# A change to a kernel

A Trainium2 kernel in Tile. Each change is traced through the code before it is run; then its result is given, and at the end why.

## The inputs

From the reference program:

~~~python
D_MODEL = 1024
BATCH = 1
SEQ = 512
DEPTH = 2
HEAD_DIM = 64
N_Q_HEADS = 8
N_KV_HEADS = 2
GQA_GROUP = N_Q_HEADS // N_KV_HEADS
WINDOW = 128
ROPE_THETA = 10000.0
RET_HEADS = 4
RET_QK_DIM = 128
RET_V_DIM = 2 * RET_QK_DIM
RET_CHUNK = 128
RET_THETA = 10000.0
D_FF = 4 * D_MODEL
EPS = 1e-6
ATT_Q = N_Q_HEADS * HEAD_DIM
ATT_KV = N_KV_HEADS * HEAD_DIM
RET_QK = RET_HEADS * RET_QK_DIM
RET_V = RET_HEADS * RET_V_DIM
SPLIT_SIZES = (ATT_Q, ATT_KV, ATT_KV, RET_QK, RET_QK, RET_V, RET_V, D_MODEL, D_MODEL)
W_IN = sum(SPLIT_SIZES)
SPLIT_POINTS = tuple(int(v) for v in np.cumsum(SPLIT_SIZES)[:-1])
kernel_name = "hybrid_swa_sink_retention_gated"
_drawn_inputs = setup_inputs
def setup_inputs(seed: int = 0) -> dict:
    key = jax.random.key(seed)
    ks = jax.random.split(key, 12)
    f32 = jnp.float32
    def nrm(k, shape, fan_in):
        return jax.random.normal(k, shape, f32) * (fan_in ** -0.5)
    return {
        "x": jax.random.normal(ks[0], (BATCH, SEQ, D_MODEL), f32),
        "g_mix": 1.0 + 0.05 * jax.random.normal(ks[1], (DEPTH, D_MODEL), f32),
        "w_in": nrm(ks[2], (DEPTH, D_MODEL, W_IN), D_MODEL),
        "sinks": 0.5 * jax.random.normal(ks[3], (DEPTH, N_Q_HEADS), f32),
        "w_a": nrm(ks[4], (DEPTH, ATT_Q, D_MODEL), ATT_Q),
        "w_b": nrm(ks[5], (DEPTH, RET_V, D_MODEL), RET_V),
        "w_out": nrm(ks[6], (DEPTH, D_MODEL, D_MODEL), D_MODEL),
        "g_mlp": 1.0 + 0.05 * jax.random.normal(ks[7], (DEPTH, D_MODEL), f32),
        "w_up": nrm(ks[8], (DEPTH, D_MODEL, D_FF), D_MODEL),
        "w_down": nrm(ks[9], (DEPTH, D_FF, D_MODEL), D_FF),
        "g_final": 1.0 + 0.05 * jax.random.normal(ks[10], (D_MODEL,), f32),
    }
def setup_inputs(seed=0):
    import zlib
    import numpy as np
    out = dict(_drawn_inputs(seed))
    spreads = {}
    factors = {'sinks': 7.584}
    for name, (base, spread) in spreads.items():
        noise = np.random.default_rng([zlib.crc32(name.encode()), seed]).standard_normal(out[name].shape)
        drawn = base * np.exp(spread * noise) if base else spread * noise
        out[name] = __import__('jax').numpy.asarray(drawn.astype(out[name].dtype))
    for name, factor in factors.items():
        out[name] = (out[name] * factor).astype(out[name].dtype)
    return out
~~~

## The kernel

This version passes the check below. Parts that the changes do not touch are left out, as marked.

~~~python
from contextlib import ExitStack
from functools import partial
import numpy as np
import concourse.bass as bass
import concourse.tile as tile
from concourse import mybir
from concourse._compat import with_exitstack
from concourse.masks import make_identity
F32 = mybir.dt.float32
F32R = mybir.dt.float32r
AF = mybir.ActivationFunctionType
ALU = mybir.AluOpType
AX = mybir.AxisListType
PSUM = bass.MemoryType.PSUM
P = 128
T = 512
D = 1024
KD = D // P
DEPTH = 2
NB = T // P
HEAD_DIM = 64
N_Q = 8
N_KV = 2
RET_HEADS = 4
RET_QK = 128
RET_V = 256
D_FF = 4096
EPS = 1e-6
MASKED = -3.0e38
O_Q = 0
O_K = O_Q + N_Q * HEAD_DIM
O_V = O_K + N_KV * HEAD_DIM
O_RQ = O_V + N_KV * HEAD_DIM
O_RK = O_RQ + RET_HEADS * RET_QK
O_RV = O_RK + RET_HEADS * RET_QK
O_RG = O_RV + RET_HEADS * RET_V
O_GA = O_RG + RET_HEADS * RET_V
O_GB = O_GA + D
N_IN = 46
UNIT = 1024
WARM = 10
PACE = 0.8
DEEP = 3
DELAY = 2
ASIDE = 48
FIRST_WIDE, LAST_WIDE = 6, 32
BETWEEN = (0, 2, 4, 5)
PARKED = (("w_b", 0), ("w_b", 2), ("w_out", 2), ("w_out", 4), ("w_out", 6))
H = T // 2
CROSSED = (0, 1, 4, 5, 2, 3, 6, 7)
def unit_order():
    def plain(name, *at):
        return [(name, i) for i in range(*at)]
    def pairs(src, *firsts):
        return [("pair", j, part, src) for j in firsts for part in range(4)]
    order = plain("w_in", 26) + plain("w_a", 4) + plain("w_in", 26, 46)
    order += pairs("w_b", 0, 2) + plain("w_b", 4, 8)
    order += plain("w_out", 2) + pairs("w_out", 2, 4, 6)
    for what, q, i in mlp_sequence():
        if what == "first":
            order += plain("w_up", 4)
        elif what == "pair":
            order += pairs("w_up", 8 * q + 2 * i)
        elif what == "down":
            order += plain("w_down", 8 * q + 2 * i, 8 * q + 2 * i + 2)
        else:
            order += plain("w_down", 8 * q, 8 * q + 8)
    return order
def mlp_sequence():
    seq = [("first", 0, 0), ("pair", 0, 2), ("pair", 0, 3)]
    for q in range(3):
        for i in range(4):
            seq += [("down", q, i), ("pair", q + 1, i)]
    return seq + [("last", 3, 0)]
def wide(chunk):
    return FIRST_WIDE <= chunk < LAST_WIDE
class Slots:
    def __init__(self, tiles):
        self.free = [[(t, i) for i in range(4)] for t in tiles]
    def one(self):
        part = [f for f in self.free if 0 < len(f) < 4]
        f = min(part, key=len) if part else next(f for f in self.free if f)
        return f.pop(0)
    def four(self):
        i = next(i for i, f in enumerate(self.free) if len(f) == 4)
        got, self.free[i] = self.free[i], []
        return got[0][0], got
    def give(self, *slots):
        for s in slots:
            own = [f for f in self.free if f and f[0][0] is s[0]]
            if own:
                own[0].append(s)
            else:
                next(f for f in self.free if not f).append(s)
def view(slot):
    return slot[0][:, slot[1], :]
@with_exitstack
def decoder(ctx, tc, xT, x_first, w_in, w_a, w_b, w_out, w_up, w_down, tables, decay, band, triangles, g_last, out):
    nc = tc.nc
    weights = {"w_in": w_in, "w_a": w_a, "w_b": w_b, "w_out": w_out, "w_up": w_up, "w_down": w_down}
    const = ctx.enter_context(tc.tile_pool(name="const", bufs=1))
    wpool = ctx.enter_context(tc.tile_pool(name="wpool", bufs=3))
    tmp = ctx.enter_context(tc.tile_pool(name="tmp", bufs=6))
    small = ctx.enter_context(tc.tile_pool(name="small", bufs=6))
    dram = ctx.enter_context(tc.tile_pool(name="dram", bufs=1, space=bass.MemoryType.DRAM))
    ps_mm = ctx.enter_context(tc.tile_pool(name="ps_mm", bufs=5, space=PSUM))
    ps_aux = ctx.enter_context(tc.tile_pool(name="ps_aux", bufs=3, space=PSUM))
    def f32(ap):
        return ap.bitcast(F32)
    def temp(name="t"):
        return tmp.tile([P, T], F32, tag="t", name=name)
    def big(name, dtype=F32):
        return tmp.tile([P, 2, T], dtype, tag="big", name=name, bufs=7)
    def bank(pool, name):
        return pool.tile([P, T], F32, tag=pool.name, name=name)
    n_gain, n_sink = 2 * DEPTH * KD, DEPTH * N_Q
    little_x = const.tile([P, P + KD * T], F32, name="x")
    gain = little_x[:, P - n_gain : P]
    sink = little_x[:, P - n_gain - n_sink : P - n_gain]
    eps, half, keep = (little_x[:, a : a + n] for a, n in ((0, 1), (8, N_KV), (16, P // 2)))
    keep = keep.bitcast(mybir.dt.uint8)
    x = little_x[:, P:].rearrange("p (k t) -> p k t", t=T)
    slots = Slots([const.tile([P, 4, T], F32R, name=f"r{i}") for i in range(14)])
    spill, aside = (dram.tile([P, KD, T], F32, name=n) for n in ("spill", "aside"))
    order = [(layer, *u) for layer in range(DEPTH) for u in unit_order()]
    raws, parts, homes = {}, {}, []
    state = {"next": 0, "loaded": 0, "split": 0}
    def halves(i):
        return (slice(0, UNIT // 2), slice(UNIT // 2, UNIT)) if i < 3 else (slice(0, UNIT),)
    last_low = []
    def raw_tile():
        return wpool.tile([P, UNIT], F32, tag="raw", name="raw")
    x_next = [1]
    def load_x():
        k = x_next[0]
        x_next[0] += 1
        nc.sync.dma_start(x[:, k, :], xT[:, k, :])
    def load_until(n):
        while state["loaded"] < min(n, len(order)):
            i = state["loaded"]
            layer, name, j = order[i][:3]
            if name == "pair":
                load_part(i)
            else:
                raws[i] = raw_tile()
                for at in halves(i):
                    queue = nc.scalar if i == 0 and at.start == 0 else nc.sync
                    queue.dma_start(raws[i][:, at], weights[name][layer, j][:, at])
                    if i < 3:
                        load_x()
            state["loaded"] += 1
    LEFT, RIGHT = slice(0, UNIT // 2), slice(UNIT // 2, UNIT)
    park = {at: dram.tile([P, 4, T], F32, name="park_%s_%d" % at) for at in PARKED}
    def is_parked(i):
        return order[i][1] == "pair" and (order[i][4], order[i][2]) in park
    def load_part(i):
        layer, _, j, part, src = order[i]
        one, two = (weights[src][layer, j + a] for a in range(2))
        if is_parked(i):
            sums = park[src, j]
            raws[i] = raw_tile()
            sides = ((one[:, LEFT], sums[:, 0, :]), (sums[:, 1, :], one[:, RIGHT]), (sums[:, 2, :], sums[:, 3, :]), (two[:, LEFT],))
            for side, part_of in zip((LEFT, RIGHT), sides[part]):
                nc.sync.dma_start(raws[i][:, side], part_of)
            return
        if part == 0:
            raws[i] = raw_tile()
            nc.sync.dma_start(raws[i][:, LEFT], one[:, LEFT])
            raws[i + 3] = raw_tile()
            nc.sync.dma_start(raws[i + 3], two)
        elif part == 1:
            raws[i] = big("raw2").rearrange("p a t -> p (a t)")
            nc.sync.dma_start(raws[i][:, RIGHT], one[:, RIGHT])
    def raws_ahead(layer, src, j):
        two = [big("ahead").rearrange("p a t -> p (a t)") for _ in range(2)]
        for b, w in enumerate(two):
            nc.sync.dma_start(w, weights[src][layer, j + b])
        return two
    def sums_ahead(src, j, two):
        w1, w2 = two
        s1 = temp("ahead1")
        nc.vector.tensor_tensor(s1, w2[:, RIGHT], w2[:, LEFT], ALU.add)
        nc.vector.tensor_tensor(w2[:, RIGHT], w1[:, LEFT], w2[:, RIGHT], ALU.subtract)
        nc.vector.tensor_tensor(w1[:, LEFT], s1, w1[:, LEFT], ALU.subtract)
        nc.vector.tensor_tensor(w1[:, RIGHT], w1[:, RIGHT], w1[:, LEFT], ALU.subtract)
        for n, part in enumerate((s1, w1[:, LEFT], w2[:, RIGHT], w1[:, RIGHT])):
            nc.sync.dma_start(park[src, j][:, n, :], part)
    def add_part(i):
        part = order[i][3]
        if part == 0:
            w2 = raws[i + 3]
            nc.vector.tensor_tensor(raws[i][:, RIGHT], w2[:, RIGHT], w2[:, LEFT], ALU.add)
        elif part == 1:
            w1 = raws[i - 1]
            nc.vector.tensor_tensor(raws[i][:, LEFT], w1[:, RIGHT], w1[:, LEFT], ALU.subtract)
        elif part == 2:
            raws[i] = big("raw3").rearrange("p a t -> p (a t)")
            w1, w2, z2 = raws[i - 2], raws[i + 1], raws[i - 1]
            nc.vector.tensor_tensor(raws[i][:, LEFT], w1[:, LEFT], w2[:, RIGHT], ALU.subtract)
            nc.vector.tensor_tensor(raws[i][:, RIGHT], z2[:, RIGHT], z2[:, LEFT], ALU.subtract)
    def split_until(n):
        while state["split"] < min(n, len(order)):
            i = state["split"]
            load_until(i + 3)
            paired = order[i][1] == "pair"
            if paired and not is_parked(i):
                add_part(i)
            raw = raws[i]
            if homes and i >= len(order) - len(homes):
                home = homes[len(order) - 1 - i]
                hi, lo = (home[:, 2 * a : 2 * a + 2, :].rearrange("p a t -> p (a t)") for a in range(2))
            else:
                first = (ASIDE, ASIDE) if paired else (0, 0)
                if paired and order[i][4] == "w_up" and wide(order[i][2]):
                    first = (ASIDE, 0)
                hi, lo = (
                    wpool.tile([P, UNIT + P], F32R, tag=n, name=n)[:, a : a + UNIT] for n, a in zip(("hi", "lo"), first)
                )
            for at in (LEFT,) if paired and order[i][3] == 3 else halves(i):
                if i == 0 and at.start == 0:
                    nc.vector.tensor_copy(hi[:, at], raw[:, at])
                else:
                    nc.scalar.activation(hi[:, at], raw[:, at], AF.Copy)
                last_low[:] = [nc.vector.tensor_tensor(lo[:, at], raw[:, at], f32(hi[:, at]), ALU.subtract).ins]
            raws.pop(i - 3 if paired and not is_parked(i) else i, None)
            parts[i] = (hi, lo)
            state["split"] += 1
    def unit(name, layer):
        i = state["next"]
        assert order[i][:2] == (layer, name), (order[i], layer, name)
        state["next"] += 1
        split_until(i + 3)
        return parts.pop(i)
    nc.sync.dma_start(little_x[:, P - n_gain - n_sink : P + T], x_first)
    load_until(3)
    load_x()
    ones = const.tile([P, P], F32R, name="ones")
    nc.vector.memset(f32(ones), 1.0)
    nc.scalar.activation(eps, f32(ones)[:, 0:1], AF.Sqrt)
    nc.scalar.activation(eps, f32(ones)[:, 0:1], AF.Copy, scale=EPS)
    warm = bank(ps_aux, "warm")
    for _ in range(WARM):
        nc.tensor.matmul(warm.rearrange("p (a b) -> p a b", b=P), ones, ones.unsqueeze(1).broadcast_to([P, 4, P]), start=True, stop=True)
    mask = const.tile([P, 2 * P], F32, name="mask")
    nc.sync.dma_start(mask, band)
    nc.sync.dma_start(keep, triangles)
    ident = const.tile([P, P], F32, name="ident")
    make_identity(nc, ident)
# ... lines 249 to 253 left out
    def products(ps, pairs, start, stop, resume=False):
        n = len(pairs)
        for i, ((ah, al), (bh, bl)) in enumerate(pairs):
            more = {"skip_group_check": True} if resume else {}
            nc.tensor.matmul(ps, ah, bh, start=start and i == 0, stop=False, **more)
            nc.tensor.matmul(ps, ah, bl, start=False, stop=False, **more)
            nc.tensor.matmul(ps, al, bh, start=False, stop=stop and i == n - 1, **more)
    def split(hi, lo, src, scale=None):
        if scale is None:
            nc.scalar.activation(hi, src, AF.Copy)
            nc.vector.tensor_tensor(lo, src, f32(hi), ALU.subtract)
        else:
            nc.scalar.activation(hi, src, AF.Copy, scale=scale)
            nc.vector.scalar_tensor_tensor(lo, src, scale, f32(hi), ALU.mult, ALU.subtract)
    xs, x_homes = [], []
    def new_input():
        x_homes[:] = [slots.four() for _ in range(KD // 2)]
        xs[:] = [(x_homes[k // 2][0][:, k % 2, :], x_homes[k // 2][0][:, 2 + k % 2, :]) for k in range(KD)]
    def old_input():
        for t in x_homes:
            slots.give(*t[1])
    background = []
    credit = [0.0]
    def advance(rate=1.0):
        credit[0] += rate
        while credit[0] >= 1.0:
            credit[0] -= 1.0
            while background:
                try:
                    next(background[0])
                    break
                except StopIteration:
                    background.pop(0)
    def drain():
        while background:
            advance()
    def chunk(name, layer, moving, evacuate, rate=1.0):
        hi, lo = unit(name, layer)
        n = len(moving)
        ps = bank(ps_mm, "mm")
        pairs = [((hi[:, k * P : (k + 1) * P], lo[:, k * P : (k + 1) * P]), moving[k]) for k in range(n)]
        advance(rate)
        products(ps, pairs[: n // 2], True, False)
        advance(rate)
        products(ps, pairs[n // 2 :], False, True)
        evacuate(ps)
    def group(name, layer, moving, evacuates, meanwhile=None):
        banks = [bank(ps_mm, "mm") for _ in range(4)]
        for u in range(4):
            hi, lo = unit(name, layer)
            for j in range(2):
                k = 2 * u + j
                for c, ps in enumerate(banks):
                    cols = slice(j * T + c * P, j * T + (c + 1) * P)
                    products(ps, [((hi[:, cols], lo[:, cols]), moving[k])], k == 0, k == KD - 1)
            if meanwhile and u in meanwhile:
                meanwhile[u]()
        return [partial(evacuate, ps) for ps, evacuate in zip(banks, evacuates)]
    def all_of(steps):
        for step in steps:
            step()
    def two_chunks(name, layer, moving, evacuates):
        banks = [bank(ps_mm, "mm") for _ in range(2)]
        for u in range(2):
            hi, lo = unit(name, layer)
            for j in range(4):
                k = 4 * u + j
                for c, ps in enumerate(banks):
                    cols = slice((2 * j + c) * P, (2 * j + c + 1) * P)
                    products(ps, [((hi[:, cols], lo[:, cols]), moving[k])], k == 0, k == KD - 1)
        for ps, evacuate in zip(banks, evacuates):
            evacuate(ps)
    def square_sum(acc, src, first):
        if first:
            nc.scalar.activation(acc, src, AF.Square)
        else:
            sq = temp("sq")
            nc.scalar.activation(sq, src, AF.Square)
            nc.vector.tensor_tensor(acc, acc, sq, ALU.add)
    def sum_parts(acc, folded=True):
        sh = tmp.tile([P, T], F32R, tag="sh", name="sh", bufs=1)
        if folded:
            upper, lower = slice(0, P // 2), slice(P // 2, P)
            rest = temp("rest")[upper, :]
            nc.scalar.activation(rest, acc[lower, :], AF.Copy)
            nc.vector.tensor_tensor(rest, rest, acc[upper, :], ALU.add)
            split(sh[upper, :], sh[lower, :], rest)
            return [sh]
        sl = tmp.tile([P, T], F32R, tag="sl", name="sl", bufs=1)
        split(sh, sl, acc)
        return [sh, sl]
    def inverse_rms_apart(both, n, dest):
        ps = bank(ps_aux, "ssq")
        for i, part in enumerate(both):
            nc.tensor.matmul(ps, ones, part, start=i == 0, stop=i == len(both) - 1)
        own = temp("own")[:, :P]
        for b in range(NB):
            rows, cols = slice(32 * b, 32 * b + 32), slice(b * P, (b + 1) * P)
            nc.scalar.activation(own[rows, :], ps[rows, cols], AF.Sqrt, bias=eps[rows, :], scale=1.0 / n)
        nc.vector.reciprocal(own, own)
        row = dram.tile([NB, P], F32, tag="row", name="row", bufs=2)
        nc.sync.dma_start(row, own[0 : P : P // NB, :])
        nc.sync.dma_start(dest, row.rearrange("b t -> (b t)").unsqueeze(0).broadcast_to([P, T]))
    def inverse_rms_halved(both, n, dest):
        ps = bank(ps_aux, "ssq")
        for i, part in enumerate(both):
            nc.tensor.matmul(ps, ones, part, start=i == 0, stop=i == len(both) - 1)
        own = temp("own")[:, : T // 2]
        sides = [(slice(a * P // 2, (a + 1) * P // 2), slice(a * T // 2, (a + 1) * T // 2)) for a in range(2)]
        for rows, cols in sides:
            nc.scalar.activation(own[rows, :], ps[rows, cols], AF.Sqrt, bias=eps[rows, :], scale=1.0 / n)
        nc.vector.reciprocal(own, own)
        for rows, cols in sides:
            for there, _ in sides:
                nc.scalar.activation(dest[there, cols], own[rows, :], AF.Copy)
    def inverse_rms(both, n, dest):
        ps = bank(ps_aux, "ssq")
        for i, part in enumerate(both):
            nc.tensor.matmul(ps, ones, part, start=i == 0, stop=i == len(both) - 1)
        nc.scalar.activation(dest, ps, AF.Sqrt, bias=eps, scale=1.0 / n)
        nc.vector.reciprocal(dest, dest)
    acc_of = {}
    def scaled_input(k, which):
        split(*xs[k], x[:, k, :], gain[:, which * KD + k : which * KD + k + 1])
    def squared_input(k, which):
        if k == 0:
            acc_of[which] = tmp.tile([P, T], F32, tag="acc", name="acc", bufs=1)
        square_sum(acc_of[which], x[:, k, :], k == 0)
    class Rms:
        def __init__(self, which, folded):
            self.which, self.folded = which, folded
        def prepare(self):
            self.parts = sum_parts(acc_of.pop(self.which), self.folded)
        def finish(self):
            self.value = tmp.tile([P, T], F32, tag="rstd", name="rstd", bufs=2)
            (inverse_rms if self.folded else inverse_rms_halved)(self.parts, D, self.value)
    def end(layer, uT):
        homes.extend(slots.four()[0] for _ in range(4))
# ... lines 392 to 396 left out
        sums = [small.tile([P, 8], F32, tag="st", name="st") for _ in range(NB)]
        def turned(f, b, at=slice(0, T)):
            pt = bank(ps_aux, "xT")[:, : at.stop - at.start]
            for i, c in enumerate(range(at.start // P, at.stop // P)):
                nc.tensor.transpose(pt[:, i * P : (i + 1) * P], x[:, 4 * f + c, b * P : (b + 1) * P], ident)
            return pt
        def multiply(ps, k, b, weights, start, stop, resume=False, at=slice(0, T)):
            hi, lo = weights
            cols, rows = slice((k % 2) * T + at.start, (k % 2) * T + at.stop), slice(b * P, (b + 1) * P)
            products(ps, [(tuple(m[:, rows] for m in uT[k]), (hi[:, cols], lo[:, cols]))], start, stop, resume)
# ... lines 407 to 416 left out
        H = T // 2
        steps = [(b, at) for b in range(NB) for at in ((slice(0, T),) if b < NB - 1 else (slice(0, H), slice(H, T)))]
        def seeded(b, at):
            ps = bank(ps_mm, "mm")[:, : at.stop - at.start]
            nc.scalar.activation(ps, turned(1, b, at), AF.Copy)
            return ps
        units = [unit("w_down", layer) for _ in range(4)]
        ahead = seeded(*steps[0])
        for b, ps in enumerate(banks):
            so_far = sums[b][:, 0:1]
# ... lines 427 to 430 left out
        for i, (b, at) in enumerate(steps):
            ps = ahead
            if i + 1 < len(steps):
                ahead = seeded(*steps[i + 1])
            for k in range(KD):
                multiply(ps, k, b, units[k // 2], False, False, True, at)
# ... lines 437 to 454 left out
    def layer_body(layer):
        g_mix, g_mlp = 2 * layer, 2 * layer + 1
        rms_mix, rms_mlp = Rms(g_mix, True), Rms(g_mlp, False)
        def rstd():
            return rms_mix.value
        def forms_home():
            t = slots.four()
            form = t[0].rearrange("p a (b t) -> p (a b) t", t=H).rearrange("p (j k s) t -> p j k s t", k=2, s=2)
            return t, form
# ... lines 464 to 467 left out
            def parts_of_forms(j):
                t = by_form[2 * (j // 2) + ks // 2]
                return [t[:, :, :, s, :] for s in range(2)]
# ... lines 471 to 476 left out
        def scaled_pair(ks, which):
            b = [big("xg") for _ in range(2)]
            for part, g in ((0, ks), (1, ks + 4)):
                for i in range(2):
                    col = which * KD + g + i
                    nc.scalar.activation(b[part][:, i, :], x[:, g + i, :], AF.Copy, scale=gain[:, col : col + 1])
            return b
        def form_of(by_form):
            return lambda j: [by_form[2 * (j // 2) + k // 2][:, j % 2, k % 2, :, :] for k in range(4)]
        def block(half, tokens):
            at = slice(tokens * H, tokens * H + H)
            return [x_homes[k // 2][0][:, k % 2 :: 2, at] for k in range(4 * half, 4 * half + 4)]
        FIRST, SECOND = slice(0, H), slice(H, T)
        def narrow_pair(pool, step, form, block, put):
            def multiply(ps, weights, left, moving, start=True):
                hi, lo = weights
                cols = [slice((0 if left else 4 * P) + k * P, (0 if left else 4 * P) + (k + 1) * P) for k in range(4)]
                pairs = [((hi[:, c], lo[:, c]), m if isinstance(m, tuple) else (m[:, 0, :], m[:, 1, :])) for c, m in zip(cols, moving)]
                products(ps, pairs, start, True, not start)
# ... lines 496 to 522 left out
        def scaled_tables(i):
            raw, t = big("rawtab"), big("tab")
            nc.sync.dma_start(raw, tables[:, 2 * i : 2 * i + 2, :])
            nc.vector.tensor_tensor(t, raw, rstd().unsqueeze(1).broadcast_to([P, 2, T]), ALU.mult)
            return [t[:, j, :] for j in range(2)]
        def rotate(ps, tabs, early=False):
            a, b = temp("rot"), temp("rot2")
            nc.scalar.activation(b[0:64, :], ps[64:128, :], AF.Copy)
            nc.scalar.activation(b[64:128, :], ps[0:64, :], AF.Copy)
            if early:
                nc.scalar.activation(a, ps, AF.Copy)
            nc.vector.tensor_tensor(a, a if early else ps, tabs[0], ALU.mult)
            nc.vector.tensor_tensor(b, b, tabs[1], ALU.mult)
            nc.vector.tensor_tensor(a, a, b, ALU.add)
            return a
# ... lines 538 to 545 left out
        rcol = small.tile([P, NB], F32, tag="rcol", name="rcol", bufs=2)
        def stats():
            rms_mix.finish()
            attn_tabs.extend(scaled_tables(0))
        def squares():
            for k in range(KD):
                squared_input(k, g_mix)
        def stats_first():
            rms_mix.prepare()
            stats()
        def rstd_columns():
            for b in range(NB):
                own = temp("sm")[:, :P]
                nc.vector.tensor_tensor_reduce(
                    own, rstd()[:, b * P : (b + 1) * P], ident, 1.0, 0.0, ALU.mult, ALU.add, rcol[:, b : b + 1]
                )
        def beside(g, stack, src):
            for s in range(2):
                own, other = 64 * s + 32 * g, 64 * s + 32 - 32 * g
                nc.sync.dma_start(f32(stack)[other : other + 32, :], f32(src)[own : own + 32, :])
        def put_k(ps):
            r = rotate(ps, attn_tabs, layer == 0)
            lo = big("klo")[:, 0, :]
            for g in range(N_KV):
                nc.scalar.activation(kh[g], r, AF.Copy)
            nc.vector.tensor_tensor(lo, r, f32(kh[0]), ALU.subtract)
            for g in range(N_KV):
                nc.vector.tensor_scalar(kl[g], lo, half[:, g : g + 1], None, ALU.mult)
                beside(g, kh[g], kh[g])
        def put_v(ps):
            r = big("v")[:, 0, :]
            if layer == 0:
                nc.scalar.activation(r, ps, AF.Copy)
            nc.vector.tensor_tensor(r, r if layer == 0 else ps, rstd(), ALU.mult)
            v_box.append(r)
        def turn_v():
            r = v_box.pop()
            pt = bank(ps_aux, "vT")
            for b in range(NB):
                nc.tensor.transpose(pt[:, b * P : (b + 1) * P], r[:, b * P : (b + 1) * P], ident)
            for g in range(N_KV):
                own, other = slice(64 * g, 64 * g + 64), slice(64 - 64 * g, 128 - 64 * g)
                src = pt.rearrange("p (b e) -> p b e", e=P)[:, :, own]
                both = v_both[g].rearrange("p (b e) -> p b e", e=P)
                high = v_high[g].rearrange("p (b e) -> p b e", e=P)
                split(both[:, :, own], both[:, :, other], src)
                nc.scalar.activation(high[:, :, own], src, AF.Copy)
        qlo = []
        def put_q(c):
            def put(ps):
                r = rotate(ps, attn_tabs, layer == 0 and c < 2)
                if c % 2 == 0:
                    qlo[:] = [big("qlo")]
                lo = qlo[0][:, c % 2, :]
                for g in range(N_KV):
                    nc.scalar.activation(q_s[g][:, c, :], r, AF.Copy)
                nc.vector.tensor_tensor(lo, r, f32(q_s[0][:, c, :]), ALU.subtract)
                for g in range(N_KV):
                    beside(g, q_s[g][:, c, :], lo)
            return put
# ... lines 606 to 617 left out
        def attention():
# ... lines 619 to 657 left out
            for n in range(NB):
# ... lines 659 to 661 left out
                for c in range(4):
# ... lines 663 to 682 left out
                    st = small.tile([P, 8], F32, tag="st", name="st")
# ... lines 684 to 726 left out
        def gate(dest):
            def put(ps):
                nc.vector.tensor_tensor(dest, ps, rstd(), ALU.mult)
                nc.scalar.activation(dest, dest, AF.Sigmoid)
            return put
        mixed = [x[:, c, :] for c in range(KD)]
        def put_gate(c):
            def put(ps):
                nc.vector.tensor_tensor(mixed[c], ps, rstd(), ALU.mult)
            return put
# ... lines 737 to 740 left out
        def put_ret(box, h):
            def put(ps):
                if not ret_tabs:
                    ret_tabs.extend(scaled_tables(1))
                hi, lo = slots.one(), slots.one()
                split(view(hi), view(lo), rotate(ps, ret_tabs))
                box[h] = (hi, lo)
            return put
        def qk(h, rate=1.0, between=lambda: None):
            chunk("w_in", layer, xs, put_ret(rk, h), rate)
            between()
            chunk("w_in", layer, xs, put_ret(rq, h), rate)
        rv = {}
        def values(pair, between=lambda: None):
            banks = [bank(ps_mm, "rv") for _ in range(NB)]
            for u in range(4):
                hi, lo = unit("w_in", layer)
                for j in range(2):
                    k = 2 * u + j
                    cols = slice(j * T, (j + 1) * T)
                    for b, ps in enumerate(banks):
                        at = slice(b * P, (b + 1) * P)
                        products(
                            ps, [(tuple(m[:, at] for m in xs[k]), (hi[:, cols], lo[:, cols]))], k == 0, k == KD - 1
                        )
                    advance()
                if u % 2 == 0:
                    between()
            for b, ps in enumerate(banks):
                hi, lo = slots.one(), slots.one()
                split(view(hi), view(lo), ps, rcol[:, b : b + 1])
                rv[pair, b] = (hi, lo)
        rg, rg_next, rg_tiles = {}, {}, {}
        def put_rg(i):
            def put(ps):
                if i % 2 == 0:
                    two = rg_tiles[i // 2] = big("z")
                    rg[i], rg_next[i + 1] = two[:, 0, :], two[:, 1, :]
                else:
                    rg[i] = rg_next.pop(i)
                nc.vector.tensor_tensor(rg[i], ps, rstd(), ALU.mult)
                if i >= 4:
                    silu(i)
            return put
        def silu(i):
            s = temp("sig")
            nc.scalar.activation(s, rg[i], AF.Sigmoid)
            nc.vector.tensor_tensor(rg[i], rg[i], s, ALU.mult)
        ret = {}
        def at(both, part, j):
            if j == NB - 1:
                return view(both[0][2])[:, T // 2 + part * P : T // 2 + (part + 1) * P]
            return view(both[part][j])[:, : T - j * P]
        class Head:
            def __init__(self, h):
                self.h = h
            def scores(self, js):
                h = self.h
                if js[0] == 0:
                    self.dm = tmp.tile([P, T], F32, tag="acc", name="dm", bufs=1)
                    nc.sync.dma_start(self.dm, decay[:, h, :])
                    self.s = [[slots.one() for _ in range(3)] for _ in range(2)]
                (qh_, ql_), (kh_, kl_) = ([view(s) for s in box[h]] for box in (rq, rk))
                for j in js:
                    n = T - j * P
                    ps = bank(ps_aux, "ret")
                    rows = slice(j * P, (j + 1) * P)
                    s = temp("s")
                    (tile_h, at_h), (tile_l, at_l) = rq[h]
                    if j == NB - 1 and tile_h is tile_l and at_l > at_h:
                        both = tile_h[:, at_h : at_l + 1 : at_l - at_h, j * P :]
                        nc.tensor.matmul(ps[:, : 2 * P], kh_[:, rows], both, start=True, stop=True)
                        nc.tensor.matmul(
                            ps[:, :P], kl_[:, rows], qh_[:, j * P :], start=False, stop=True, skip_group_check=True
                        )
                        nc.scalar.activation(s[:, :P], ps[:, P : 2 * P], AF.Copy)
                        nc.vector.tensor_tensor(s[:, :P], s[:, :P], ps[:, :P], ALU.add)
                        nc.vector.tensor_tensor(s[:, :P], s[:, :P], self.dm[:, :P], ALU.mult)
                    else:
                        pairs = [((kh_[:, rows], kl_[:, rows]), (qh_[:, j * P :], ql_[:, j * P :]))]
                        products(ps[:, :n], pairs, True, True)
                        nc.vector.tensor_tensor(s[:, :n], ps[:, :n], self.dm[:, :n], ALU.mult)
                    split(at(self.s, 0, j), at(self.s, 1, j), s[:, :n])
                if js[-1] == NB - 1:
                    slots.give(*rq.pop(h), *rk.pop(h))
                    self.rr, self.sq = [], []
            def outputs(self, e):
                h = self.h
                ps = bank(ps_aux, "r")
                cols = slice((h % 2) * RET_V + e * P, (h % 2) * RET_V + (e + 1) * P)
                for j in range(NB):
                    vhi, vlo = (view(s) for s in rv[h // 2, j])
                    parts = [at(self.s, part, j) for part in range(2)]
                    if j < NB - 1:
                        products(ps[:, j * P :], [((vhi[:, cols], vlo[:, cols]), parts)], j == 0, j == NB - 2)
                last = bank(ps_aux, "last")
                both = view(self.s[0][2])[:, T // 2 :]
                nc.tensor.matmul(last[:, : 2 * P], vhi[:, cols], both, start=True, stop=True)
                nc.tensor.matmul(last[:, :P], vlo[:, cols], both[:, :P], start=False, stop=True, skip_group_check=True)
                if e == 0:
                    self.both = big("rr")
                r = self.both[:, e, :]
                nc.scalar.activation(r, ps, AF.Copy)
                for a in range(2):
                    nc.vector.tensor_tensor(r[:, T - P :], r[:, T - P :], last[:, a * P : (a + 1) * P], ALU.add)
                q = temp("sq")
                nc.scalar.activation(q, r, AF.Square)
                self.rr.append(r)
                self.sq.append(q)
                if e == 1:
                    slots.give(*self.s[0], *self.s[1])
                    if h % 2:
                        for j in range(NB):
                            slots.give(*rv.pop((h // 2, j)))
                    nc.vector.tensor_tensor(q, self.sq[0], q, ALU.add)
                    self.parts = sum_parts(q)
            def norm(self):
                self.inv = temp("inv")
                (inverse_rms if self.h == 3 else inverse_rms_apart)(self.parts, RET_V, self.inv)
            def finish(self):
                h = self.h
                for e in range(2):
                    z = rg.pop(2 * h + e)
                    nc.vector.tensor_tensor(z, z, self.inv, ALU.mult)
                    nc.vector.tensor_tensor(z, self.rr[e], z, ALU.mult)
                    hi, lo = slots.one(), slots.one()
                    split(view(hi), view(lo), z)
                    ret[2 * h + e] = (hi, lo)
        def retention(pair):
            two = [Head(2 * pair), Head(2 * pair + 1)]
            for head in two:
                for js in ((0, 1), (2, 3)):
                    head.scores(js)
                    yield
            two[0].outputs(0)
            yield
            two[0].outputs(1)
            yield
            two[1].outputs(0)
            yield
            yield
            two[0].norm()
            yield
            two[1].outputs(1)
            yield
            yield
            yield
            two[1].norm()
            yield
            yield
            while 4 * pair + 3 not in rg:
                yield
            for head in two:
                head.finish()
                yield
            for i in (pair, pair + 2):
                homes_r[i] = forms_home()
                by_form_r[i] = homes_r[i][1]
            sum_input(by_form_r, [rg_tiles[2 * pair], rg_tiles[2 * pair + 1]], 2 * pair)
        homes_r, by_form_r = [None] * 4, [None] * 4
        qk(0, PACE)
        for i in range(4):
            chunk("w_in", layer, xs, put_rg(i), PACE)
        drain()
        rstd_columns()
        with tc.issue_after(last_exp[0]):
            for hs in (slice(0, T // 2), slice(T // 2, T)):
                nc.scalar.activation(x[:, :, hs], x[:, :, hs], AF.Sigmoid)
            for i in range(4):
                silu(i)
        to_load, to_sum = [(layer, *at) for at in PARKED], []
        def load_ahead():
            if to_load:
                to_sum.append((*to_load[0][1:], raws_ahead(*to_load.pop(0))))
        def ahead():
            if to_sum:
                with tc.issue_after(last_low[0]):
                    sums_ahead(*to_sum.pop(0))
            load_ahead()
        load_ahead()
        load_ahead()
        qk(1)
        values(0, ahead)
        aT = [(a_h[:, c, :], a_l[:, c, :]) for c in range(4)]
        for u in range(4):
            hi, lo = unit("w_a", layer)
            for j in range(2):
                c = 2 * u + j
                ps = bank(ps_mm, "mm")
                pairs = []
                for k in range(4):
                    cols = slice(k * 256 + j * P, k * 256 + (j + 1) * P)
                    pairs.append(((hi[:, cols], lo[:, cols]), aT[k]))
                products(ps, pairs, True, True)
                nc.vector.tensor_tensor(mixed[c], mixed[c], ps, ALU.mult)
            if u % 2 == 0:
                ahead()
        for t in a_t:
            slots.give(*t[1])
        background.append(retention(0))
        qk(2, between=ahead)
        qk(3)
        values(1)
        drain()
        background.append(retention(1))
        for i in range(4, 8):
            chunk("w_in", layer, xs, put_rg(i), 1.25)
        gates, gate_tiles, fresh = [], [], []
        def put_aside(c):
            def put(ps):
                if c % 2 == 0:
                    fresh[:] = [big("gb")]
                gate(fresh[0][:, c % 2, :])(ps)
                if c % 2:
                    nc.sync.dma_start(aside[:, c - 1 : c + 1, :], fresh[0])
            return put
        for c in range(KD):
            chunk("w_in", layer, xs, put_aside(c), 1.25)
        drain()
        old_input()
        def gate_tile():
            c = len(gates)
            two = big("gate")
            nc.sync.dma_start(two, aside[:, c : c + 2, :])
            gate_tiles.append(two)
            gates.extend(two[:, j, :] for j in range(2))
        ms = {}
        def split_mixed(c, m):
            hi, lo = slots.one(), slots.one()
            split(view(hi), view(lo), m)
            ms[CROSSED[c]] = (hi, lo)
        def put_mixed(c):
            def put(ps):
                m = gates[c]
                nc.vector.tensor_tensor(m, ps, m, ALU.mult)
                nc.vector.tensor_tensor(m, m, mixed[CROSSED[c]], ALU.add)
                split_mixed(c, m)
            return put
        rT = [tuple(view(s) for s in ret[k]) for k in range(KD)]
        delayed = []
        def delayed_step():
            turn = iter(range(6))
            def step(ins):
                now = next(turn)
                if now in (2, 4) and delayed:
                    with tc.issue_after(ins):
                        delayed.pop(0)()
            return step
        def mixed_pair(c):
            gate_tile()
            two, own = gate_tiles[c // 2], CROSSED[c]
            def put(i, at, src, z):
                return nc.vector.tensor_tensor(two[:, i, at], two[:, i, at], src, ALU.mult)
            narrow_pair(ps_aux if c == 0 else ps_mm, delayed_step(), form_of(by_form_r), block_r, put)
            nc.vector.tensor_tensor(two, two, x[:, own : own + 2, :], ALU.add)
            delayed.extend(partial(split_mixed, c + i, gates[c + i]) for i in range(2))
        def block_r(half, tokens):
            at = slice(tokens * H, tokens * H + H)
            return [tuple(m[:, at] for m in rT[CROSSED[k]]) for k in range(4 * half, 4 * half + 4)]
        for c in (0, 2):
            mixed_pair(c)
        all_of(delayed)
        delayed.clear()
        for t, _ in homes_r:
            slots.give(*t[1])
        homes_m = [forms_home(), None, forms_home(), None]
        by_form_m = [h and h[1] for h in homes_m]
        sum_input(by_form_m, gate_tiles[:2], 0)
        for c in range(4, KD):
            if c % 2 == 0:
                gate_tile()
            chunk("w_b", layer, rT, put_mixed(c))
        for k in range(KD):
            slots.give(*ret.pop(k))
        homes_m[1::2] = [forms_home() for _ in range(2)]
        by_form_m[:] = [h[1] for h in homes_m]
        sum_input(by_form_m, gate_tiles[2:], 2)
        source = xT if layer == 0 else spill
        for c in range(KD):
            nc.sync.dma_start(x[:, c, :], source[:, c, :])
        new_input()
        def next_input(c):
            scaled_input(c, g_mlp)
            squared_input(c, g_mlp)
        def put_x(c):
            def put(ps):
                nc.vector.tensor_tensor(x[:, c, :], x[:, c, :], ps, ALU.add)
                delayed.append(partial(next_input, c))
            return put
        def add_to_x(c):
            def put(i, at, src, z):
                own = x[:, c + i, at] if isinstance(i, int) else x[:, c : c + 2, at]
                return nc.vector.tensor_tensor(own, own, src, ALU.add)
            return put
        mT = [tuple(view(s) for s in ms[k]) for k in range(KD)]
        def block_m(half, tokens):
            at = slice(tokens * H, tokens * H + H)
            return [tuple(m[:, at] for m in mT[k]) for k in range(4 * half, 4 * half + 4)]
        two_chunks("w_out", layer, [mT[k] for k in CROSSED], [put_x(c) for c in range(2)])
        for c in range(2, KD, 2):
            pool = ps_mm if c == 4 else ps_aux
            narrow_pair(pool, delayed_step(), form_of(by_form_m), block_m, add_to_x(c))
            delayed.extend(partial(next_input, c + i) for i in range(2))
        all_of(delayed)
        for k in range(KD):
            slots.give(*ms.pop(k))
        for t, _ in homes_m:
            slots.give(*t[1])
        def positive(i, at, src, z):
            factor = rms_mlp.value[:, at]
            if not isinstance(i, int):
                factor = factor.unsqueeze(1).broadcast_to([P, 2, H])
            return nc.vector.scalar_tensor_tensor(z[:, i, at], src, 0.0, factor, ALU.max, ALU.mult)
        homes_x = [forms_home() for _ in range(4)]
        by_form = [h[1] for h in homes_x]
        form = form_of(by_form)
        up = [[] for _ in range(4)]
        up_slots = [[] for _ in range(4)]
        def put_up(ps):
            t = temp("up")
            nc.vector.scalar_tensor_tensor(t, ps, 0.0, rms_mlp.value, ALU.max, ALU.mult)
            nc.scalar.activation(t, t, AF.Square)
            hi, lo = slots.one(), slots.one()
            split(view(hi), view(lo), t)
            up[0].append((view(hi), view(lo)))
            up_slots[0].extend((hi, lo))
        def up_home():
            if any(len(f) == 4 for f in slots.free):
                t, own = slots.four()
                return t[:, 0:2, :], t[:, 2:4, :], own
            return big("uhi", F32R), big("ulo", F32R), []
        def wide_pair(first, close, pool, step):
            def multiply(ps, weights, left, moving, start=True):
                hi, lo = weights
                more = {} if start else {"skip_group_check": True}
                both = ps.rearrange("p (s t) -> p s t", t=H)
                for k, m in enumerate(moving):
                    c = slice((0 if left else 4 * P) + k * P, (0 if left else 4 * P) + (k + 1) * P)
                    nc.tensor.matmul(both, hi[:, c], m, start=start and k == 0, stop=False, **more)
                    nc.tensor.matmul(ps[:, :H], lo[:, c], m[:, 0, :], start=False, stop=k == 3 and start, **more)
            def join(dest, ps):
                side = temp("side")[:, :H]
                nc.scalar.activation(side, ps[:, H:], AF.Copy)
                nc.vector.tensor_tensor(dest, ps[:, :H], side, ALU.add)
            def join_copied(dest, ps, u):
                nc.vector.tensor_tensor(u[:, :H], u[:, :H], u[:, H:], ALU.add)
                nc.vector.tensor_tensor(u[:, :H], u[:, :H], ps[:, H:], ALU.add)
                nc.vector.tensor_tensor(dest, ps[:, :H], u[:, :H], ALU.add)
            b, a, e = (bank(pool, "mm") for _ in range(3))
            eu, bu, z = temp("eu"), temp("bu"), big("z")
            part = unit("pair", layer)
            multiply(a, part, True, block(0, 0))
            if first:
                nc.tensor.matmul(b, part[0][:, :P], xs[0][0], start=True, stop=True)
            ins = nc.vector.tensor_copy(b, a).ins if close else nc.scalar.activation(b, a, AF.Copy).ins
            step(ins)
            multiply(e, part, False, form(0))
            ins = nc.scalar.activation(eu, e, AF.Copy).ins
            step(ins)
            part = unit("pair", layer)
            multiply(b, part, True, form(1), False)
            ins = nc.scalar.activation(bu, b, AF.Copy).ins
            step(ins)
            multiply(a, part, False, block(1, 0), False)
            join(z[:, 0, :H], a)
            step(ins)
            part = unit("pair", layer)
            multiply(b, part, True, form(2), False)
            join_copied(z[:, 1, H:], b, eu)
            step(ins)
            multiply(e, part, False, block(1, 1), False)
            join_copied(z[:, 0, H:], e, bu)
            step(ins)
            part = unit("pair", layer)
            multiply(b, part, True, form(3), False)
            for half in (1, 0):
                at = slice(half * H, half * H + H)
                if half == 0:
                    join(z[:, 1, at], b)
                factor = rms_mlp.value[:, at].unsqueeze(1).broadcast_to([P, 2, H])
                nc.vector.scalar_tensor_tensor(z[:, :, at], z[:, :, at], 0.0, factor, ALU.max, ALU.mult)
            return z
        def pair(q, i, late):
            c = 8 * q + 2 * i
            pool = ps_aux if i % 2 == 0 else ps_mm
            turn = iter(range(7))
            def step(ins):
                now = next(turn)
                while late and now == BETWEEN[4 - len(late)]:
                    with tc.issue_after(ins), tc.issue_after(last_low[0]):
                        late.pop(0)()
            z = wide_pair(c == FIRST_WIDE + 2, i == 0 and q > 1, pool, step) if wide(c) else narrow_pair(pool, step, form, block, positive)
            all_of(late)
            late.clear()
            hi, lo, own = up_home()
            for i in range(2):
                nc.scalar.activation(z[:, i, :], z[:, i, :], AF.Square)
                split(hi[:, i, :], lo[:, i, :], z[:, i, :])
                up[q].append((hi[:, i, :], lo[:, i, :]))
            up_slots[q].extend(own)
        def put_down(c, last=False):
            def put(ps):
                nc.vector.tensor_tensor(x[:, c, :], x[:, c, :], ps, ALU.add)
                if last:
                    scaled_input(c, g_mix + 2)
                    squared_input(c, g_mix + 2)
                    nc.sync.dma_start(spill[:, c, :], x[:, c, :])
            return put
        def first_hooks():
            def at1():
                rms_mlp.finish()
                sum_input(by_form, scaled_pair(2, g_mlp), 2)
            return {0: lambda: (rms_mlp.prepare(), sum_input(by_form, scaled_pair(0, g_mlp), 0)), 1: at1}
        for what, q, i in mlp_sequence():
            if what == "first":
                late = group("w_up", layer, xs, [put_up] * 4, first_hooks())
            elif what == "pair":
                pair(q, i, late)
# ... lines 1159 to 1185 left out
def _by_chunk(w, cols):
    return w[:, cols].reshape(-1, P, len(cols)).transpose(1, 0, 2)
def _units_group(w, cols):
    t = _by_chunk(w, cols)
    return [t[:, 2 * u : 2 * u + 2].reshape(P, UNIT) for u in range(4)]
def _units_twos(w):
    units = []
    for i in range(0, w.shape[1], 2 * P):
        t = _by_chunk(w, np.arange(i, i + 2 * P))
        units += [t[:, 4 * u : 4 * u + 4].reshape(P, UNIT) for u in range(2)]
    return units
def _units_chunks(w, cols):
    n = UNIT // (w.shape[0] // P)
    return [_by_chunk(w, cols[i : i + n]).reshape(P, UNIT) for i in range(0, len(cols), n)]
def _w_in_units(w):
# ... lines 1201 to 1207 left out
    def pairs(o, h):
        return np.concatenate([o + h * RET_QK + 2 * r(64) + s for s in range(2)])
    def qk(h):
        return _units_chunks(w, pairs(O_RK, h)) + _units_chunks(w, pairs(O_RQ, h))
    units = _units_group(w, np.concatenate([head_k, head_v, heads_q[0], heads_q[1]]))
    units += _units_chunks(w, heads_q[2]) + _units_chunks(w, heads_q[3])
    units += _units_chunks(w, O_GA + r(D))
    units += qk(0)
    units += _units_chunks(w, O_RG + r(T))
    units += qk(1)
    units += _units_group(w, O_RV + r(T))
    units += qk(2) + qk(3)
    units += _units_group(w, O_RV + T + r(T))
    units += _units_chunks(w, O_RG + T + r(T))
    units += _units_chunks(w, O_GB + _crossed(r(D)))
    return units
def _crossed(cols):
    return cols.reshape(KD, P)[list(CROSSED)].reshape(-1)
def _swapped(u):
    return np.concatenate([u[:, UNIT // 2 :], u[:, : UNIT // 2]], 1)
def _out_units(w):
    r = np.arange
    units = _units_twos(w[_crossed(r(D))][:, : 2 * P])
    return units + [_swapped(u) if i % 2 else u for i, u in enumerate(_units_chunks(w, 2 * P + r(D - 2 * P)))]
def _ret_units(w):
    cols = _crossed(np.arange(D))
    paired = _units_chunks(w[cols], cols[:T])
    return [_swapped(u) if i % 2 else u for i, u in enumerate(paired)] + _units_chunks(w, cols[T:])
def _up_units(w):
    units = _units_group(w, np.arange(T))
    for i, u in enumerate(_units_chunks(w, np.arange(T, D_FF))):
        units.append(np.concatenate([u[:, UNIT // 2 :], u[:, : UNIT // 2]], 1) if i % 2 else u)
    return units
def _down_units(w, last):
    units = []
    for q in range(4):
        rows = w[q * D : (q + 1) * D]
        if q < 3:
            units += _units_twos(rows)
        elif last:
            units += _units_group(rows, np.arange(T)) + _units_group(rows, T + np.arange(T))
        else:
            units += _half_grouped(rows)
    return units
def _half_grouped(w):
    r = np.arange
    return _units_group(w, r(T)) + _units_chunks(w, T + r(T))
def _stack(w, of):
    return np.ascontiguousarray(np.stack([np.stack(of(m)) for m in w]))
def _tables():
# ... lines 1258 to 1260 left out
    ang = pos[None, :] * np.tile(inv, 4)[:, None]
# ... lines 1262 to 1264 left out
    ang_r = pos[None, :] * np.tile(theta, 2)[:, None]
# ... lines 1266 to 1272 left out
    before = np.arange(P)[None, :] < np.arange(P)[:, None]
    triangles = np.concatenate([before, ~before], 1).astype(np.uint8)
    return rotary, decay, band, triangles
def _laid_out(x, g_mix, w_in, sinks, w_a, w_b, w_out, g_mlp, w_up, w_down, g_final):
    r = np.arange
    wa_rows = np.concatenate([(4 * g + c) * HEAD_DIM + r(HEAD_DIM) for c in range(4) for g in range(2)])
# ... lines 1279 to 1284 left out
    return {
# ... lines 1286 to 1288 left out
        "w_a": _stack(w_a, lambda w: _units_chunks(w[wa_rows], r(D))),
        "w_b": _stack(w_b, _ret_units),
        "w_out": _stack(w_out, _out_units),
        "w_up": _stack(w_up, _up_units),
        "w_down": np.ascontiguousarray(np.stack([np.stack(_down_units(m, l == DEPTH - 1)) for l, m in enumerate(w_down)])),
        "tables": rotary,
# ... lines 1295 to 1299 left out
def kernel(**inputs):
# ... lines 1301 to 1304 left out
    args = {
        n: nc.dram_tensor(f"{n}_in", a.shape, mybir.dt.from_np(a.dtype), kind="ExternalInput").ap()
        for n, a in arrays.items()
    }
    out = nc.dram_tensor("y_out", (T, D), F32, kind="ExternalOutput").ap()
# ... lines 1310 to 1315 left out
~~~

## The check

Each version is built for the chip and then run in the instruction-level simulator with its race detector on. The run must end, and the outputs must be finite and agree with the reference within bounds. A version can fail by a data race, a semaphore race, a deadlock, NaN or inf, wrong values, a read of memory that it has not written, or a refusal by the build. The simulator fills memory that was never written with NaN and refuses most reads of bytes that still belong to an earlier tile. Tile gives a tile its slot at its first write; tiles of one tag take their slots in the order in which the code first writes them, while other ready work may be reordered; a deadlock over slots is found when the kernel is built.

## Change 1, to the kernel above

~~~diff
--- before.py
+++ after.py
@@ -45,7 +45,7 @@
 ASIDE = 48
 FIRST_WIDE, LAST_WIDE = 6, 32
 BETWEEN = (0, 2, 4, 5)
-PARKED = (("w_b", 0), ("w_b", 2), ("w_out", 2), ("w_out", 4), ("w_out", 6))
+PARKED = (("w_b", 0), ("w_b", 2), ("w_out", 2), ("w_out", 4), ("w_out", 6), ("w_up", 4), ("w_up", 6))
 H = T // 2
 CROSSED = (0, 1, 4, 5, 2, 3, 6, 7)
 def unit_order():
@@ -939,8 +939,8 @@
             slots.give(*t[1])
         background.append(retention(0))
         qk(2, between=ahead)
-        qk(3)
-        values(1)
+        qk(3, between=ahead)
+        values(1, ahead)
         drain()
         background.append(retention(1))
         for i in range(4, 8):
~~~

### Trace

1. Hunks.
   - Hunk 1: `PARKED` gains `("w_up", 4)` and `("w_up", 6)`. It touches `park` (two more DRAM tiles `[P, 4, T]`), `is_parked`, `to_load` (7 entries per layer), and through `raws_ahead`/`sums_ahead` the tags `big` (bufs=7) and `t` (bufs=6).
   - Hunk 2: `qk(3)` and `values(1)` receive `ahead`, giving one call plus two.

2. Are the parked sums the right ones for `w_up`? The normal path gives part 0 (w1L, w2R+w2L), part 1 (s1−w1L, w1R), part 2 (w1L−w2R, w1R−(s1−w1L)) and part 3 w2L. `sums_ahead` stores s1, s1−w1L, w1L−w2R and w1R−that, and `sides` puts them in the same halves. Chunk 6 is `wide`, but `add_part` never looks at `wide`, and `first = (ASIDE, 0)` still depends only on the order entry. The values agree.

3. Are the unit indices right? `mlp_sequence` starts with first, pair (0,2), pair (0,3), so j = 4 and 6. `raws_ahead` reads `weights[src][layer, j + b]`, units 4,5 and 6,7, the units that `load_part` takes.

4. Is every sum made before it is read? Two `load_ahead()` calls take sets 1 and 2. `values(0, ahead)` calls at u=0,2, the `w_a` loop at u=0,2, `qk(2)` once, `qk(3)` once and `values(1)` twice: 8 calls for 7 sums. The eighth finds both lists empty. `w_up` pairs load much later, so the sums precede them.

5. Which sets are loaded when? Each `ahead` sums one set, then loads one.
   - Calls 1 to 4 sum sets 1 to 4 and load sets 3 to 6. Before, call 4 loaded nothing.
   - Call 5, inside `qk(2)`, sums set 5 and loads set 7.
   - Call 6, inside `qk(3)`, sums set 6. Call 7 sums set 7.

   So between calls 5 and 6 sets 6 and 7 are both held: 4 `big` tiles, where the old code held none after call 5.

6. What else holds `big` there?
   - `put_rg(0..3)` made two `z` tiles, read by `finish` and then by the `sum_input` call of `retention(0)`: 2.
   - `scaled_tables(1)` made `tab`, kept in `ret_tabs` and still read by `rotate(ps, ret_tabs)` in `qk(3)`: 1. `rawtab` is finished.

   The total between calls 5 and 6 is 2 + 1 + 4 = 7, all seven slots. At the two opening `load_ahead()` calls it is also 7, but there the next `big` comes after set 1's sums.

7. Is another `big` first written between calls 5 and 6? `chunk` calls `advance` twice, with rate 1.0 here, so one generator step each.
   - `qk(2)` rk chunk: head 0 `scores((0,1))` and `((2,3))`; then call 5.
   - `qk(2)` rq chunk: head 1 scores, two steps.
   - `qk(3)` rk chunk, first advance: `two[0].outputs(0)`, where `self.both = big("rr")` is first written by `nc.scalar.activation(r, ps, AF.Copy)`. Second advance: `outputs(1)`.
   - Then `put_ret`, and only then `between()`, which is call 6.

   The `rr` write is therefore the eighth claimant of seven slots.

8. Could later work free a slot while `rr` waits?
   - Set 6: its release needs `sums_ahead`, which starts with `s1 = temp("ahead1")`, tag `t`. Before it in tag order stands `q = temp("sq")` of `outputs(0)`, first written by `nc.scalar.activation(q, r, AF.Square)`, which reads `r`, the `rr` tile. First writes of one tag keep code order, so `s1` cannot get its slot before `sq`, and `sq` needs `rr`.
   - Set 7: summed after set 6, also with a `temp`.
   - `tab`: its last readers are `put_ret` in `qk(3)`, whose `rotate` writes `temp("rot")` and `temp("rot2")` after `sq`.
   - `z`: `finish` multiplies by `self.inv`, a later `temp`, and reads `self.rr[e]`.

   The cycle is `rr` → big slot → set 6 sums → `ahead1` → `sq` → `rr`. Reordering of other ready work does not break it.

9. Does the hidden `attention` code matter for the count? It was drained before `rstd_columns()`. Any `big` it still held would only tighten the shortage. `sum_input` is left out, but it runs after `finish`.

10. The DRAM growth is 2 × 1 MiB and adds no SBUF. The new sums on the vector engine use legal SBUF operands of the same form as before.

11. Forecast: the sums and indices are right, but seven `big` slots are all held when `rr` must be written, and each holder's release stands behind `sq` in tag `t`. That is certain on every schedule and is met at build time, as a deadlock over slots.

Verdict before the run: it deadlocks (chance of passing: 5 in 100).

### Result

The version deadlocked.

~~~text
DeadlockException: Deadlock detected!
Tile dm_2396 (needed by I-2397, InstDMACopy from kernel.py::801) is waiting for a slot of tag 'acc' of pool 'tmp' (bufs=1); all of that tag's slots are held by dm_2325.
Tile rr_1970 (needed by I-1971, InstActivation from kernel.py::843) is waiting for a slot of tag 'big' of pool 'tmp' (bufs=7); all of that tag's slots are held by ahead_1749, ahead_1750, ahead_1871, ahead_1872, tab_1090, z_1241, z_1323.
Tile last_1998 (needed by I-1999, InstMatmult from kernel.py::838) is waiting for a slot of tag 'ps_aux' of pool 'ps_aux' (bufs=3); all of that tag's slots are held by last_1967, r_1957, r_1988.
Tile hi_2184 (needed by I-2186, InstActivation from kernel.py::223) is waiting for a slot of tag 'hi' (without tag= or offset=, a tile's tag is its name) of pool 'wpool' (bufs=3); all of that tag's slots are held by hi_1952, hi_2045, hi_2108.
Tile rv_2105 (needed by I-2121, InstMatmult from kernel.py::258) is waiting for a slot of tag 'ps_mm' of pool 'ps_mm' (bufs=5); all of that tag's slots are held by mm_1956, mm_2049, rv_2102, rv_2103, rv_2104.
Tile raw_2212 (needed by I-2213, InstDMACopy from kernel.py::148) is waiting for a slot of tag 'raw' (without tag= or offset=, a tile's tag is its name) of pool 'wpool' (bufs=3); all of that tag's slots are held by raw_2043, raw_2106, raw_2182.
If the tiles on a line above must be live at the same time, raise bufs= for their tag or give some of them another tag.
  line 1310, in kernel: with tile.TileContext(nc, schedule_with_timeline_sim=True) as tc:
~~~

## Trying a fix

Steps 7 and 8 found it: rr_1970 waits while set 6 (ahead_1749, ahead_1750), set 7 (ahead_1871, ahead_1872), tab_1090, z_1241 and z_1323 hold all seven big slots. Call 5 must not load set 7; call 6 can, after summing set 6.

~~~diff
--- before.py
+++ after.py
@@ -917,5 +917,6 @@
                 with tc.issue_after(last_low[0]):
                     sums_ahead(*to_sum.pop(0))
-            load_ahead()
+            if len(to_load) > 1 or not to_sum:
+                load_ahead()
         load_ahead()
         load_ahead()
~~~

Calls 1 to 4 load as before, and call 5 holds set 7 back. The first rr is then the sixth big tile. Call 6 sums set 6 before loading set 7; with two z, tab and both rr tiles, the total is seven. Call 7 frees set 7. Remaining risks are a big tile in the left-out sum_input, or a fault in the w_up reload that the deadlock hid. Chance of passing: 82 in 100.

The patched version passed the check.

The run confirms that all seven sets and both `w_up` pairs pass; the patched version was not run on a chip. The patch cures the fault for the check, giving up only the early load of set 7. "Call 5 must not load set 7" holds for the calls as change 1 places them, with one sum in each. Calling `ahead()` at every `u` of the `w_a` loop would be another way: by count the call inside `qk(2)` would then make the seventh sum, before `rr` is written. That variant was not run. The risk named in `sum_input` was a guess at left-out lines.

## Why change 1 failed

Deciding rule, from the check's description: tiles of one tag are first written in code order, so a sum that opens with a later `temp` cannot free a slot for an earlier `temp`'s input. With five `PARKED` entries the call inside `qk(2)` summed the last set and loaded nothing, so no `ahead` tile was left when `outputs(0)` first wrote `rr`.

On a chip. The build stops while the instructions are being ordered, so no program exists and nothing reaches a chip.

The trace in hindsight. Steps 5 to 8 decided it, and the count of seven holders with `rr` as the eighth claimant stands. The result does not print the `sq` to `ahead1` order of step 8, which rests on the code and the rule for first writes. Step 9 rested on left-out `attention` lines, but the holder list shows none of its tiles in `big`. Steps 2 and 3 could not be tested in the failing version, which was never built; the patched version runs the parked path for `("w_up", 4)` and for the wide pair at 6, and its outputs agree.

To carry over. When a prefetch list grows, count the slots of its tag between each load and the next call that consumes it, including tiles claimed by background steps advanced inside the chunk before that call, and check whether the releasing code needs another tag behind those steps.
